# A change to a kernel

A Trainium2 kernel in raw Bass. Each change is traced through the code before it is run; then its result is given, and at the end why.

## The inputs

From the reference program:

~~~python
D_MODEL = 2048
BATCH = 1
SEQ = 256
DEPTH = 1
D_CONV = 512
N_CONV_GROUPS = 4
D_ATT = 1024
N_HEADS = 8
HEAD_DIM = 128
D_CFM = 512
N_CFM_GROUPS = 4
D_MIX = D_CONV + D_ATT + D_CFM
D_IN = 3 * D_CONV + 3 * D_ATT + 2 * D_CFM
SHORT_CONV_W = 3
CFM_CONV_W = 31
MOBA_BLOCK = 256
MOBA_TOPK = 3
Q_CHUNK = 64
N_GROUPS = 4
EXPERTS_PER_GROUP = 8
N_EXPERTS = N_GROUPS * EXPERTS_PER_GROUP
TOPK_IN_GROUP = 2
D_EXPERT = 512
ROW_BLOCK = 128
EPS = 1e-6
NEG = -1e30
kernel_name = 'hymba_parallel_conv_moba_conformer_hmoe'
_drawn_inputs = setup_inputs
def setup_inputs(seed: int = 0) -> dict:
    key = jax.random.key(seed)
    ks = jax.random.split(key, 20)
    L, D = DEPTH, D_MODEL
    def nrm(k, shape, scale):
        return jax.random.normal(k, shape, jnp.float32) * scale
    return {
        'x': nrm(ks[0], (BATCH, SEQ, D), 1.0),
        'norm1_g': 1.0 + nrm(ks[1], (L, D), 0.01),
        'w_in': nrm(ks[2], (L, D, D_IN), D ** -0.5),
        'conv_a_w': nrm(ks[3], (L, SHORT_CONV_W, D_CONV), SHORT_CONV_W ** -0.5),
        'conv_c_w': nrm(ks[4], (L, CFM_CONV_W, D_CFM), CFM_CONV_W ** -0.5),
        'conv_c_b': nrm(ks[5], (L, D_CFM), 0.01),
        'ln_c_g': 1.0 + nrm(ks[6], (L, D_CFM), 0.01),
        'ln_c_b': nrm(ks[7], (L, D_CFM), 0.01),
        'w_out': nrm(ks[8], (L, D_MIX, D), D_MIX ** -0.5),
        'norm2_g': 1.0 + nrm(ks[9], (L, D), 0.01),
        'router_g_w': nrm(ks[10], (L, D, N_GROUPS), D ** -0.5),
        'router_g_b': nrm(ks[11], (L, N_GROUPS), 0.01),
        'router_e_w': nrm(ks[12], (L, D, N_EXPERTS), D ** -0.5),
        'router_e_b': nrm(ks[13], (L, N_EXPERTS), 0.01),
        'w_gate': nrm(ks[14], (L, N_EXPERTS, D, D_EXPERT), D ** -0.5),
        'w_up': nrm(ks[15], (L, N_EXPERTS, D, D_EXPERT), D ** -0.5),
        'w_down': nrm(ks[16], (L, N_EXPERTS, D_EXPERT, D), D_EXPERT ** -0.5),
        'final_g': 1.0 + nrm(ks[17], (D,), 0.01),
    }
def setup_inputs(seed=0):
    import zlib
    import numpy as np
    out = dict(_drawn_inputs(seed))
    spreads = {}
    factors = {'norm1_g': 2.909,
     'conv_c_b': 3.441,
     'ln_c_g': 14.004,
     'ln_c_b': 49.054,
     'norm2_g': 3.218,
     'router_g_b': 8.883,
     'router_e_b': 19.693,
     'final_g': 180.779}
    for name, (base, spread) in spreads.items():
        noise = np.random.default_rng([zlib.crc32(name.encode()), seed]).standard_normal(out[name].shape)
        drawn = base * np.exp(spread * noise) if base else spread * noise
        out[name] = __import__('jax').numpy.asarray(drawn.astype(out[name].dtype))
    for name, factor in factors.items():
        out[name] = (out[name] * factor).astype(out[name].dtype)
    return out
~~~

## The kernel

This version passes the check below. Parts that the changes do not touch are left out, as marked.

~~~python
from contextlib import ExitStack
import concourse.bass as bass
from concourse import mybir
ALU = mybir.AluOpType
ACT = mybir.ActivationFunctionType
AX = mybir.AxisListType
F32 = mybir.dt.float32
F32R = mybir.dt.float32r
I32 = mybir.dt.int32
U32 = mybir.dt.uint32
P = 128
S = 256
T = S // P
D = 2048
C = D // P
NB = 512
# ... lines 17 to 20 left out
GROUPS, PER_GROUP = 4, 8
E = GROUPS * PER_GROUP
SLOTS = 2 * S
OVER = 3
# ... lines 25 to 31 left out
N_FIRST = len(FIRST_BLOCKS)
N_HALVES = N_HEADS // HALF_HEADS
OUT_BLOCK0 = N_FIRST + 3 * N_HALVES
MOE_BLOCK0 = OUT_BLOCK0 + D // NB
# ... lines 36 to 41 left out
def hybrid_moe_program(nc, a, out, y_sorted):
    with ExitStack() as ctx:
        def sb(name, shape, dt=F32):
            return ctx.enter_context(nc.sbuf_tensor(name, shape, dt))
        def sem(name):
            return ctx.enter_context(nc.semaphore(name))
        x_tok = sb("x_tok", [P, T, D])
# ... lines 49 to 53 left out
        ZC = S + TAPS_A - 1
        HCW = S + TAPS_C - 1
        Q0, K0, V0 = 0, HALF_HEADS * S, 2 * HALF_HEADS * S
        CV0 = V0 + T * NB
# ... lines 58 to 62 left out
        zone_u = sb("zone_u", [P, max(Z0 + J * ZC, (C + 1) * SLOTS)])
        def u3(at, a_, b_, pat="p (a b) -> p a b"):
            return zone_u[:, at:at + a_ * b_].rearrange(pat, a=a_)
        hT_hi, hT_lo = (z[:, :].rearrange("p (c s) -> p c s", c=C) for z in (h_hi, h_lo))
        h_tok = u3(0, T, D)
# ... lines 68 to 73 stand in the diff
        sqT = u3(HC0, J, S)
        hcT, zT = u3(HC0, J, HCW), u3(Z0, J, ZC)
        logits, probs = u3(HC0, 2, SOFT), u3(HC0 + 2 * SOFT, 2, SOFT)
        probsT = zone_u[:, HC0 + 4 * SOFT:HC0 + 5 * SOFT]
        x_sorted = u3(0, C, SLOTS)
        x_sorted_pad = zone_u[:, C * SLOTS:C * SLOTS + P]
        win_hi, win_lo = (z[:, 0:C * P].rearrange("p (c n) -> p c n", c=C) for z in (h_hi, h_lo))
# ... lines 81 to 86 stand in the diff
        rstdT = sb("rstdT", [P, S])
# ... lines 88 to 102 stand in the diff
        over = sb("over", [P, 4, E])
        row_of = sb("row_of", [P, E + OVER])
        ramp = sb("ramp", [P, E])
        iota_row = sb("iota_row", [P, SLOTS])
        iota_p = sb("iota_p", [P, 1])
        start_i = sb("start_i", [1, E + OVER + 1], I32)
        over_i = sb("over_i", [1, 2 * OVER], I32)
        row_i = sb("row_i", [P, E + OVER], I32)
        row_now = sb("row_now", [P, 1], I32)
        slot_i = sb("slot_i", [P, 2 * T], I32)
        with ExitStack() as mixers:
            y_hi, y_lo = (mixers.enter_context(nc.sbuf_tensor(n, [P, C * S], F32R)) for n in ("y_hi", "y_lo"))
        y_rows = sb("y_rows", [P, D])
        silu_g = sb("silu_g", [P, NB])
        hidden = sb("hidden", [P, NB])
        final_w = sb("final_w", [P, D])
        yT_hi, yT_lo = (z[:, :].rearrange("p (c s) -> p c s", c=C) for z in (y_hi, y_lo))
        h2_hi, h2_lo = (z[:, :].rearrange("p (t d) -> p t d", t=T) for z in (y_hi, y_lo))
        h2_hi_c, h2_lo_c = (z[:, :].rearrange("p (t k c) -> p t c k", t=T, c=C) for z in (y_hi, y_lo))
        bank = [ctx.enter_context(nc.psum_tensor(f"bank{i}", [P, NB], F32)) for i in range(8)]
        x_loaded = [sem(f"x_loaded{t}") for t in range(T)]
        par_loaded = sem("par_loaded")
        router_loaded = sem("router_loaded")
        w_loaded = [sem(f"w_loaded{m}") for m in range(STAGES)]
        hi_made = sem("hi_made")
        lo_made = sem("lo_made")
# ... lines 129 to 138 stand in the diff
        turned = sem("turned")
        turned_h2 = sem("turned_h2")
        h2_lo_made = sem("h2_lo_made")
# ... lines 142 to 156 left out
        h2_hi_made = sem("h2_hi_made")
# ... lines 158 to 176 left out
        mixed_added = sem("mixed_added")
# ... lines 178 to 188 left out
        tables_ready = sem("tables_ready")
# ... lines 190 to 197 left out
        store_started = sem("store_started")
        rows_free = sem("rows_free")
        fg_loaded = sem("fg_loaded")
# ... lines 201 to 209 stand in the diff
        NMAX, ESUM, ERCP = small[:, 8:12], small[:, 12:16], small[:, 16:20]
        GM, GS, GR, PGRP, KM4 = (col(20 + 2 * i, 2) for i in range(5))
        EM, ES, ER, Q1, Q2, KM8 = (col(30 + 2 * i, 2) for i in range(6))
        GATE1, GATE2, TOP = col(42, 2), col(44, 2), col(46, 2)
        SLOT = small[:, 48:52]
        KOV, NONE = small[:, 52:55], small[:, 55:58]
# ... lines 216 to 218 left out
        CM = C // STAGES
        def chunk(n):
            return n + 1
        def columns(w, c0):
            return [w[:, m * CM:(m + 1) * CM, bass.ds(c0, NB)] for m in range(STAGES)]
# ... lines 224 to 226 left out
        def load(sp, b, chunks):
            for m, src in enumerate(chunks):
                if not (isinstance(b, int) and b == 0):
                    sp.wait_ge(lo_made, chunk(4 * b + (m - 4)))
                dst = stage[m][:, :]
                if len(src.shape) == 3:
                    dst = dst.rearrange("p (c n) -> p c n", c=CM)
                sp.dma_start(dst, src).then_inc(w_loaded[m], 16)
        def split_hi(act, b, br, m):
            act.wait_ge(w_loaded[m], b * 16 + 16)
            if not (isinstance(b, int) and 4 * b + m < PARTS):
                act.wait_ge(used, chunk(4 * b + (m - PARTS)))
            nc.scalar.activation(w_hi[(br + m) % PARTS][:, :], stage[m][:, :], ACT.Copy).then_inc(hi_made, 1)
        def split_lo(dve, b, br, m):
            i = (br + m) % PARTS
            dve.wait_ge(hi_made, chunk(4 * b + m))
            nc.vector.tensor_tensor(w_lo[i][:, :], stage[m][:, :], w_hi[i][:, :].bitcast(F32),
                                    ALU.subtract).then_inc(lo_made, 1)
        def x_sorted_from(first):
            return zone_u[:, bass.ds(first, C * SLOTS)].rearrange("p (c n) -> p c n", c=C)[:, :, 0:P]
        def g_block(e):
            return e * 3 + (MOE_BLOCK0 - 1)
# ... lines 249 to 252 left out
        def _(sp):
            for t in range(T):
                sp.dma_start(x_tok[:, t, :], a["x"][0, t * P:(t + 1) * P, :]).then_inc(x_loaded[t], 16)
            for row, src in ((R_WA, a["conv_a_w"][0]), (R_WC, a["conv_c_w"][0]), (R_CB, a["conv_c_b"]),
                             (R_LG, a["ln_c_g"]), (R_LB, a["ln_c_b"])):
                sp.dma_start(par[row:row + src.shape[0], :], src).then_inc(par_loaded, 16)
            sp.dma_start(g1[:, :], a["norm1_g"][0].rearrange("(p c) -> p c", c=C)).then_inc(par_loaded, 16)
            for n, c0 in enumerate(FIRST_BLOCKS):
                load(sp, n, columns(w_in, c0))
                if n == 0:
# ... lines 263 to 270 stand in the diff
            for b in range(D // NB):
                load(sp, OUT_BLOCK0 + b, columns(w_out, b * NB))
            load(sp, MOE_BLOCK0, expert(0, 0))
            load(sp, MOE_BLOCK0 + 1, expert(1, 0))
            sp.wait_ge(sorted_done, C)
            sp.dma_start(final_w[:, :], a["final_g"].rearrange("(o d) -> o d", o=1).broadcast_to([P, D])).then_inc(fg_loaded, 16)
            with sp.Fori(1, E) as e:
                load(sp, g_block(e), expert(0, e))
                load(sp, g_block(e) + 1, expert(1, e))
                load(sp, g_block(e) + 2, expert(2, e - 1))
            load(sp, g_block(E), expert(2, E - 1))
            sp.wait_ge(tables_ready, 1)
            flag = sp.value_load(over_i[0:1, OVER:OVER + 1], min_val=0, max_val=E)
            with sp.If(flag > 0):
                with sp.Fori(E, E + OVER) as t:
                    e = sp.value_load(over_i[0:1, bass.ds(t - E, 1)], min_val=0, max_val=E - 1)
                    for which in range(3):
                        load(sp, over_block(t) + which, expert(which, e))
            for t in range(T):
                sp.wait_ge(fin_ready, t + 1)
                sp.dma_start(out[t * P:(t + 1) * P, :], x_tok[:, t, :]).then_inc(stored, 16)
            sp.wait_ge(stored, 16 * T)
        @block.gpsimd
        def _(pool):
            step = [0]
            def link(ins):
                step[0] += 1
# ... lines 298 to 303 stand in the diff
                               base=0, pattern=[[-1, P]], channel_multiplier=1).then_inc(consts, 1)
            pool.iota(bias_d[:, 0:P], pattern=[[1, P]], base=0, channel_multiplier=-1,
                      allow_small_or_imprecise_dtypes=True)
# ... lines 307 to 315 left out
            pool.iota(ramp[:, :], pattern=[[-1, E]], base=E, channel_multiplier=0,
                      allow_small_or_imprecise_dtypes=True).then_inc(consts, 1)
            pool.iota(iota_p[:, :], pattern=[[1, 1]], base=0, channel_multiplier=1,
# ... lines 319 to 324 stand in the diff
            def store_rows(t):
                pool.wait_ge(y_act, 2 * t + 4)
                pool.wait_ge(y_dve, 2 * t + 4)
                pool.wait_ge(row_ready, t + 1)
                pool.sem_inc(store_started, 1)
                pool.indirect_dma_start(
                    out=y_sorted, out_offset=bass.IndirectOffsetOnAxis(ap=row_now[:, 0:1], axis=0),
                    in_=y_rows[:, :], in_offset=None, bounds_check=SLOTS - 1, oob_is_err=False).then_inc(y_stored, 16)
                pool.wait_ge(y_stored, 16 * t + 16)
                pool.sem_inc(rows_free, 1)
            pool.wait_ge(tables_ready, 1)
            with pool.Fori(0, E) as e:
                store_rows(e)
            flag = pool.value_load(over_i[0:1, OVER:OVER + 1], min_val=0, max_val=E)
            with pool.If(flag > 0):
                with pool.Fori(E, E + OVER) as t:
                    store_rows(t)
            for t in range(T):
                for k in range(2):
                    pool.indirect_dma_start(
                        out=stage[k * T + t][:, :], out_offset=None, in_=y_sorted,
                        in_offset=bass.IndirectOffsetOnAxis(ap=slot_i[:, k * T + t:k * T + t + 1], axis=0),
                        bounds_check=SLOTS - 1, oob_is_err=True).then_inc(gathered[t], 16)
        @block.scalar
        def _(act):
            step = [0]
            def link(ins):
# ... lines 352 to 357 stand in the diff
            act.wait_ge(mean_sq, 1)
            nc.scalar.activation(RT_, MS, ACT.Sqrt).then_inc(root, 1)
            act.wait_ge(par_loaded, 16 * 6)
# ... lines 361 to 366 left out
            def split_block(b, br, between):
                split_hi(act, b, br, 0)
                split_hi(act, b, br, 1)
                between()
                split_hi(act, b, br, 2)
                split_hi(act, b, br, 3)
            def nothing():
# ... lines 374 to 389 left out
            for j in range(J):
                act.wait_ge(ln_centred, j + 1)
                nc.scalar.activation(sqT[:, j, :], cvT[:, j, :], ACT.Square).then_inc(ln_square, 1)
# ... lines 393 to 395 left out
            with act.Fori(0, N_HALVES) as f:
                b0 = f * 3 + N_FIRST
                def q_out():
                    act.wait_ge(used, chunk(4 * b0 + 3))
                    for j in range(J):
                        nc.scalar.activation(qT[:, j, :], bank[4 + j][:, 0:S], ACT.Copy, scale=float(P) ** -0.5).then_inc(proj_act, 1)
# ... lines 402 to 411 left out
                for h in range(HALF_HEADS):
                    b = h % 2
                    act.wait_ge(neg_max, f * HALF_HEADS + (h + 1))
                    for lo, hi, i in ((0, P, 0), (P, 3 * P, 1)):
                        nc.scalar.activation(probs[:, b, lo:hi], logits[:, b, lo:hi], ACT.Exp,
                                             bias=NMAX[:, 2 * b + i:2 * b + i + 1],
                                             accum_out=ESUM[:, 2 * b + i:2 * b + i + 1]).then_inc(exps, 1)
# ... lines 419 to 423 left out
            for m in range(3):
                split_hi(act, OUT_BLOCK0, OUT_BLOCK0 % 3, m)
            act.wait_ge(ln_eps, 1)
            nc.scalar.activation(rstdT[:, :], rstdT[:, :], ACT.Sqrt).then_inc(ln_root, 1)
            for j in range(J):
                act.wait_ge(ln_scaled, j + 1)
                nc.scalar.activation(cvT[:, j, :], cvT[:, j, :], ACT.Silu, bias=parT[:, j, R_LB:R_LB + 1],
                                     scale=parT[:, j, R_LG:R_LG + 1]).then_inc(ln_out, 1)
            for j in range(J):
# ... lines 433 to 447 stand in the diff
                for i in range(2):
                    nc.scalar.activation(h2T[:, 2 * k + i, :], bank[k % 4][:, i * S:(i + 1) * S], ACT.Copy,
                                         scale=g2[:, 2 * k + i:2 * k + i + 1]).then_inc(turned_act, 1)
            for t in range(T):
                act.wait_ge(h_ready, T + t + 1)
                act.wait_ge(used, chunk(4 * MOE_BLOCK0 - 1))
                nc.scalar.activation(h2_hi[:, t, :], h_tok[:, t, :], ACT.Copy).then_inc(h2_hi_made, 1)
# ... lines 455 to 457 left out
            nc.scalar.activation(r8[:, 1], r8[:, 0], ACT.Exp).then_inc(rt, 1)
# ... lines 459 to 464 left out
            def window(t):
                first = act.value_load(start_i[0:1, bass.ds(t, 1)], min_val=0, max_val=SLOTS)
# ... lines 467 to 469 left out
            def turn_out(t):
                act.wait_ge(hidden_turned, t + 1)
                nc.scalar.activation(hiddenT_hi, bank[2][:, :], ACT.Copy).then_inc(hidden_hi, 1)
            def rows_out(t, down_block):
                act.wait_ge(used, chunk(4 * down_block + 3))
                act.wait_ge(rows_free, t + 1)
# ... lines 476 to 482 stand in the diff
            b = MOE_BLOCK0
            split_hi(act, b, b % 3, 3)
            for m in range(2):
                split_hi(act, b + 1, (b + 1) % 3, m)
            act.wait_ge(used, chunk(4 * b + 3))
            silu_of(0)
            for m in range(2, 4):
                split_hi(act, b + 1, (b + 1) % 3, m)
            act.wait_ge(used, chunk(4 * b + 7))
            window(1)
            def expert_round(e, former_rows):
                b, br = g_block(e), (MOE_BLOCK0 + 2) % 3
                split_hi(act, b, br, 0)
                split_hi(act, b, br, 1)
                if former_rows:
                    rows_out(e - 2, b - 1)
                split_hi(act, b, br, 2)
                split_hi(act, b, br, 3)
                split_hi(act, b + 1, br + 1, 0)
                turn_out(e - 1)
                split_hi(act, b + 1, br + 1, 1)
                split_hi(act, b + 1, br + 1, 2)
                silu_of(e)
                split_hi(act, b + 1, br + 1, 3)
                split_hi(act, b + 2, br + 2, 0)
                split_hi(act, b + 2, br + 2, 1)
                split_hi(act, b + 2, br + 2, 2)
                window(e + 1)
                split_hi(act, b + 2, br + 2, 3)
# ... lines 512 to 524 stand in the diff
                    b, br = over_block(t), OVER_BLOCK0 % 3
                    for m in range(4):
                        split_hi(act, b, br, m)
                    for m in range(3):
                        split_hi(act, b + 1, br + 1, m)
                    silu_of(t)
                    split_hi(act, b + 1, br + 1, 3)
                    split_hi(act, b + 2, br + 2, 0)
                    split_hi(act, b + 2, br + 2, 1)
                    turn_out(t)
                    split_hi(act, b + 2, br + 2, 2)
                    window(t + 1)
# ... lines 537 to 546 stand in the diff
            step = [0]
            def link(ins):
                step[0] += 1
                ins.then_inc(dve_step, 1)
                dve.wait_ge(dve_step, step[0])
            V = nc.vector
            def rstd_of(n):
                dve.wait_ge(sum_sq, 2 * n)
                V.tensor_scalar(MS, SS, 1.0 / D, EPS, ALU.mult, ALU.add).then_inc(mean_sq, 1)
                dve.wait_ge(root, n)
                link(V.reciprocal(RSTD, RT_))
            rstd_of(1)
            for t in range(T):
                V.tensor_scalar(h_tok[:, t, :], x_tok[:, t, :], RSTD[:, t:t + 1], None, ALU.mult).then_inc(h_ready, 1)
# ... lines 561 to 570 left out
            def split_block(b, br, between=None):
                for m in range(4):
                    split_lo(dve, b, br, m)
                    if between is not None:
                        between(m)
            def gated(m):
# ... lines 577 to 583 left out
                for j in range(J):
                    V.tensor_scalar(cvT[:, j, :], hcT[:, j, 0:S], parT[:, j, R_WC:R_WC + 1],
                                    parT[:, j, R_CB:R_CB + 1], ALU.mult, ALU.add).then_inc(conv_tap, 1)
            def taps(first, last):
                with dve.Fori(first, last) as i:
                    for j in range(J):
                        dve.wait_ge(conv_tap, i * J + (j + 1 - J))
                        V.scalar_tensor_tensor(cvT[:, j, :], hcT[:, j, bass.ds(i, S)], parT[:, j, bass.ds(i + R_WC, 1)],
                                               cvT[:, j, :], ALU.mult, ALU.add).then_inc(conv_tap, 1)
# ... lines 593 to 621 left out
            V.engine_nop().then_inc(conv_done, 1)
# ... lines 623 to 627 left out
            for j in range(J):
                V.scalar_tensor_tensor(cvT[:, j, :], bank[4][:, 0:S], -1.0 / NB, cvT[:, j, :], ALU.mult,
                                       ALU.add).then_inc(ln_centred, 1)
            for j in range(J):
                dve.wait_ge(y_hi_made, j + 1)
                V.tensor_tensor(yT_lo[:, j, :], tmpT[:, j, :], yT_hi[:, j, :].bitcast(F32), ALU.subtract).then_inc(ya_ready, 1)
            dve.wait_ge(ln_var, 1)
            V.tensor_scalar(rstdT[:, :], bank[5][:, 0:S], 1.0 / NB, EPS, ALU.mult, ALU.add).then_inc(ln_eps, 1)
            dve.wait_ge(consts, CONSTS)
            with dve.Fori(0, N_HALVES) as f:
# ... lines 638 to 644 left out
                def out_lo(h):
                    dve.wait_ge(y_hi_made, f * HALF_HEADS + (J + h + 1))
                    at = bass.ds(f * HALF_HEADS + (J + h), 1)
                    V.tensor_tensor(yT_lo[:, at, :].rearrange("p a s -> p (a s)"), bank[3][:, 0:S],
                                    yT_hi[:, at, :].bitcast(F32).rearrange("p a s -> p (a s)"),
                                    ALU.subtract).then_inc(att_copied, 1)
# ... lines 651 to 672 left out
            for m in range(3):
                split_lo(dve, OUT_BLOCK0, OUT_BLOCK0 % 3, m)
# ... lines 675 to 678 left out
            for j in range(J):
                dve.wait_ge(y_hi_made, J + N_HEADS + j + 1)
                V.tensor_tensor(yT_lo[:, 3 * J + j, :], cvT[:, j, :], yT_hi[:, 3 * J + j, :].bitcast(F32),
                                ALU.subtract).then_inc(yc_ready, 1)
            split_lo(dve, OUT_BLOCK0, OUT_BLOCK0 % 3, 3)
            def add_mixed(b):
                dve.wait_ge(used, chunk(4 * (OUT_BLOCK0 + b) + 3))
                for t in range(T):
                    at = x_tok[:, t, b * NB:(b + 1) * NB]
                    V.tensor_tensor(at, at, bank[2 * b + t][:, :], ALU.add).then_inc(mixed_added, 1)
# ... lines 689 to 709 stand in the diff
            def spread(v, n):
                return v.unsqueeze(2).broadcast_to([P, T, n])
            link(V.tensor_reduce(GM, lgrp, AX.X, ALU.max))
            V.tensor_tensor(r4[:, 0], lgrp, spread(GM, GROUPS), ALU.subtract).then_inc(rt_in, 1)
            dve.wait_ge(rt, 1)
            link(V.tensor_reduce(GS, r4[:, 1], AX.X, ALU.add))
            link(V.reciprocal(GR, GS))
            link(V.tensor_tensor(r4[:, 1], r4[:, 1], spread(GR, GROUPS), ALU.mult))
            link(V.tensor_reduce(PGRP, r4[:, 1], AX.X, ALU.max))
            def first_max(dst, vals, top, key, km, n):
                link(V.tensor_tensor(key, vals, spread(top, n), ALU.is_equal))
                link(V.tensor_tensor(key, key, ramp[:, E - n:E].unsqueeze(1).broadcast_to([P, T, n]), ALU.mult))
                link(V.tensor_reduce(km, key, AX.X, ALU.max))
                link(V.tensor_tensor(dst, key, spread(km, n), ALU.is_equal))
            first_max(r4[:, 3], r4[:, 1], PGRP, r4[:, 2], KM4, GROUPS)
            for t in range(T):
                link(V.tensor_tensor(r32[:, 0, t, :].rearrange("p (g e) -> p g e", g=GROUPS),
                                     lg[:, t, GROUPS:].rearrange("p (g e) -> p g e", g=GROUPS),
                                     r4[:, 3, t, :].unsqueeze(2).broadcast_to([P, GROUPS, PER_GROUP]), ALU.mult))
                link(V.tensor_reduce(r8[:, 2, t, :], r32[:, 0, t, :].rearrange("p (g e) -> p e g", g=GROUPS), AX.X, ALU.add))
            link(V.tensor_reduce(EM, r8[:, 2], AX.X, ALU.max))
            V.tensor_tensor(r8[:, 0], r8[:, 2], spread(EM, PER_GROUP), ALU.subtract).then_inc(rt_in, 1)
            dve.wait_ge(rt, 2)
            link(V.tensor_reduce(ES, r8[:, 1], AX.X, ALU.add))
            link(V.reciprocal(ER, ES))
            link(V.tensor_tensor(r8[:, 1], r8[:, 1], spread(ER, PER_GROUP), ALU.mult))
            link(V.tensor_reduce(Q1, r8[:, 1], AX.X, ALU.max))
            first_max(r8[:, 3], r8[:, 1], Q1, r8[:, 2], KM8, PER_GROUP)
            link(V.scalar_tensor_tensor(r8[:, 1], r8[:, 3], -2.0, r8[:, 1], ALU.mult, ALU.add))
            link(V.tensor_reduce(Q2, r8[:, 1], AX.X, ALU.max))
            first_max(r8[:, 4], r8[:, 1], Q2, r8[:, 2], KM8, PER_GROUP)
            link(V.tensor_tensor(TOP, Q1, Q2, ALU.add))
# ... lines 742 to 746 left out
            for k in range(2):
                for t in range(T):
                    link(V.tensor_tensor(chosen[:, k, t, :].rearrange("p (g e) -> p g e", g=GROUPS),
# ... lines 750 to 755 stand in the diff
                link(V.tensor_tensor(r32[:, k], chosen[:, k], posv, ALU.mult))
                link(V.tensor_reduce(SLOT[:, k * T:(k + 1) * T], r32[:, k], AX.X, ALU.add))
            dve.wait_ge(consts, CONSTS + 1)
            for t in range(T):
                link(V.tensor_scalar(pick[:, t, :], iota_row[:, :], SLOT[:, t:t + 1], None, ALU.is_equal))
                V.scalar_tensor_tensor(pick[:, t, :], iota_row[:, :], SLOT[:, T + t:T + t + 1], pick[:, t, :].bitcast(F32), ALU.is_equal,
                                       ALU.add).then_inc(pick_ready, 1)
            link(V.tensor_copy(slot_i[:, :], SLOT))
            link(V.memset(starts[:, E + OVER:], 0.0))
# ... lines 765 to 796 stand in the diff
                first = dve.value_load(start_i[0:1, bass.ds(t, 1)], min_val=0, max_val=SLOTS)
                dve.wait_ge(win_hi_made, t + 1)
                V.tensor_tensor(win_lo, x_sorted_from(first), win_hi.bitcast(F32), ALU.subtract).then_inc(win_ready, 1)
# ... lines 800 to 802 left out
            def turn_out(t):
                dve.wait_ge(hidden_hi, t + 1)
                V.tensor_tensor(hiddenT_lo, bank[2][:, :], hiddenT_hi.bitcast(F32), ALU.subtract).then_inc(hiddenT_ready, 1)
            def rows_out(t, down_block):
                dve.wait_ge(used, chunk(4 * down_block + 3))
                dve.wait_ge(rows_free, t + 1)
# ... lines 809 to 819 stand in the diff
            def expert_round(e, former_rows):
                b, br = g_block(e), (MOE_BLOCK0 + 2) % 3
                split_lo(dve, b, br, 0)
                split_lo(dve, b, br, 1)
                if former_rows:
                    rows_out(e - 2, b - 1)
                split_lo(dve, b, br, 2)
                split_lo(dve, b, br, 3)
                split_lo(dve, b + 1, br + 1, 0)
                turn_out(e - 1)
                for m in range(1, 4):
                    split_lo(dve, b + 1, br + 1, m)
                for m in range(3):
                    split_lo(dve, b + 2, br + 2, m)
                window(e + 1)
                hidden_of(e)
                split_lo(dve, b + 2, br + 2, 3)
# ... lines 837 to 847 stand in the diff
            with dve.If(flag > 0):
                with dve.Fori(E, E + OVER) as t:
                    b, br = over_block(t), OVER_BLOCK0 % 3
                    split_block(b, br)
                    split_block(b + 1, br + 1)
                    dve.wait_ge(used, chunk(4 * b + 7))
                    hidden_of(t)
                    split_lo(dve, b + 2, br + 2, 0)
                    split_lo(dve, b + 2, br + 2, 1)
                    turn_out(t)
                    split_lo(dve, b + 2, br + 2, 2)
                    window(t + 1)
                    split_lo(dve, b + 2, br + 2, 3)
                    rows_out(t, b + 2)
            for t in range(T):
                dve.wait_ge(gathered[t], 32)
# ... lines 864 to 876 stand in the diff
        def _(pe):
            M = nc.tensor
            def turn_all(base, even):
                for k in range(C // 2):
# ... lines 881 to 887 left out
                    for i in range(2):
                        for t in range(T):
                            ins = M.transpose(bank[k % 4][:, i * S + t * P:i * S + (t + 1) * P],
                                              h_tok_c[:, t, 2 * k + i, :], ident[:, :])
# ... lines 892 to 897 left out
            pe.wait_ge(h_ready, T)
# ... lines 899 to 908 left out
            def channels(b, br, banks):
                for m in range(STAGES):
                    hi, lo = parts(b, br, m)
# ... lines 912 to 917 left out
            def rows(b, br, banks, left_hi, left_lo, before_chunk=None):
                for m in range(STAGES):
                    if before_chunk is not None:
                        before_chunk(m)
                    hi, lo = parts(b, br, m)
# ... lines 923 to 946 left out
            with pe.Fori(0, N_HALVES) as f:
# ... lines 948 to 952 left out
                def score(h):
                    if h >= 2:
                        pe.wait_ge(neg_max, g + (h - 1))
                    dst = bank[6 + h % 2]
                    M.matmul(dst[:, 0:P], qT[:, h, 0:P], kT[:, h, 0:P], start=True, stop=True)
                    M.matmul(dst[:, P:3 * P], qT[:, h, P:S], kT[:, h, :], start=True, stop=True).then_inc(scores, 1)
# ... lines 959 to 962 left out
                for h in range(HALF_HEADS):
# ... lines 964 to 973 left out
                    M.matmul(bank[3][:, 0:P], v_tok[:, 0, hd], probsT[:, 0:P], start=True, stop=True)
                    M.matmul(bank[3][:, P:S], v_tok[:, 0, hd], probsT[:, P:2 * P], start=True, stop=False)
                    M.matmul(bank[3][:, P:S], v_tok[:, 1, hd], probsT[:, 2 * P:3 * P], start=False, stop=True).then_inc(att_out, 1)
# ... lines 977 to 981 left out
            for i in range(D // NB):
                b = OUT_BLOCK0 + i
                rows(b, b % 3, bank[2 * i:2 * i + 2], yT_hi, yT_lo, yc_there if i == 0 else None)
            pe.wait_ge(mixed_added, 2 * (D // NB))
            pe.wait_ge(h_ready, 2 * T)
# ... lines 987 to 999 stand in the diff
            for t in range(T):
                ins = M.matmul(bank[5][0:E, 0:P], chosen[:, 2, t, :], ones[:, :], start=(t == 0), stop=(t == T - 1))
            ins.then_inc(cnt_done, 1)
            pe.wait_ge(cnt_copied, 1)
            for t in range(T):
                dst = bank[4][:, 128 + t * E:128 + (t + 1) * E]
                M.matmul(dst, before[:, :], chosen[:, 2, t, :], start=True, stop=False)
                for tt in range(t):
                    M.matmul(dst, ones[:, :], chosen[:, 2, tt, :], start=False, stop=False)
                M.matmul(dst, cntT, before[0:E, 0:E], start=False, stop=True)
            M.matmul(bank[4][:, 192:192 + E], cntT, before[0:E, 0:E], start=True, stop=True)
            for t in range(T):
                ins = M.matmul(bank[4][:, 224:224 + E], ones[:, :], chosen[:, 2, t, :], start=(t == 0), stop=(t == T - 1))
            ins.then_inc(pos_done, 1)
            pe.wait_ge(pick_ready, T)
            pe.wait_ge(h2_lo_made, T)
# ... lines 1016 to 1032 left out
            def down(t, b, br):
                pe.wait_ge(hiddenT_ready, t + 1)
                for j in range(J):
                    hi, lo = parts(b, br, j)
# ... lines 1037 to 1059 left out
            pe.wait_ge(tables_ready, 1)
# ... lines 1061 to 1086 left out
~~~

## The check

Each version is built for the chip and then run in the instruction-level simulator with its race detector on. The run must end, and the outputs must be finite and agree with the reference within bounds. A version can fail by a data race, a semaphore race, a deadlock, NaN or inf, wrong values, a read of memory that it has not written, or a refusal by the build. The simulator fills memory that was never written with NaN and refuses most reads of bytes that still belong to an earlier tile.

## Change 1, to the kernel above

~~~diff
--- before.py
+++ after.py
@@ -68,6 +68,8 @@
         h_tok_c = zone_u[:, 0:T * D].rearrange("p (t k c) -> p t c k", t=T, c=C)
         h2T = u3(T * D, C, S)
         par = zone_u[0:N_PAR, T * D:T * D + NB]
+        rg = zone_u[:, T * D + NB:T * D + NB + C * GROUPS]
+        re = zone_u[:, T * D + 2 * NB:T * D + 2 * NB + C * E]
         qT, kT = u3(Q0, HALF_HEADS, S), u3(K0, HALF_HEADS, S)
         v_tok = u3(V0, T, NB)
         cvT, tmpT = u3(CV0, J, S), u3(TMP0, J, S)
@@ -81,6 +83,7 @@
         hiddenT_hi, hiddenT_lo = (z[:, C * P:C * P + NB] for z in (h_hi, h_lo))
         pick = h_hi[:, C * P + NB:C * P + NB + T * SLOTS].rearrange("p (t n) -> p t n", t=T)
         ident = sb("ident", [P, P])
+        warm = sb("warm", [1, 1])
         ones = sb("ones", [P, P])
         before = sb("before", [P, P])
         bias_d = sb("bias_d", [P, 3 * P])
@@ -88,15 +91,15 @@
         parT = sb("parT", [P, J, N_PAR])
         g1 = sb("g1", [P, C])
         g2 = sb("g2", [P, C])
-        rg = sb("rg", [P, C * GROUPS])
-        re = sb("re", [P, C * E])
-        rbias = sb("rbias", [1, GROUPS + E])
+        rw = sb("rw", [P, C, GROUPS + E])
+        rbias = sb("rbias", [GROUPS + E, 1])
         small = sb("small", [P, 64])
         lg = sb("lg", [P, T, GROUPS + E])
         r4 = sb("r4", [P, 4, T, GROUPS])
         r8 = sb("r8", [P, 6, T, PER_GROUP])
         r32 = sb("r32", [P, 4, T, E])
         chosen = sb("chosen", [P, 3, T, E])
+        logitsT = zone_u[0:GROUPS + E, C * SLOTS + 2 * P:C * SLOTS + 2 * P + S]
         cntT = zone_u[0:E, C * SLOTS + P:C * SLOTS + 2 * P]
         starts = sb("starts", [P, E + OVER + 1])
         counts = sb("counts", [P, E + OVER])
@@ -129,10 +132,16 @@
         used = sem("used")
         consts = sem("consts")
         pads = sem("pads")
+        rw_ready = sem("rw_ready")
+        lt_done = sem("lt_done")
+        lt_copied = sem("lt_copied")
+        starts_ready = sem("starts_ready")
         pool_step = sem("pool_step")
         par_turned = sem("par_turned")
         par_ready = sem("par_ready")
         sum_sq = sem("sum_sq")
+        sq_made = sem("sq_made")
+        warm_set = sem("warm_set")
         mean_sq = sem("mean_sq")
         root = sem("root")
         h_ready = sem("h_ready")
@@ -201,9 +210,11 @@
         slot_ready = sem("slot_ready")
         gathered = [sem(f"gathered{t}") for t in range(T)]
         fin_ms = sem("fin_ms")
+        fin_added = sem("fin_added")
         fin_root = sem("fin_root")
         fin_ready = sem("fin_ready")
         stored = sem("stored")
+        sq_parts = sb("sq_parts", [P, T, D // NB])
         def col(i, n=1):
             return small[:, i:i + n]
         SS, MS, RT_, RSTD = col(0, 2), col(2, 2), col(4, 2), col(6, 2)
@@ -263,8 +274,8 @@
                     sp.dma_start(g2[:, :], a["norm2_g"][0].rearrange("(p c) -> p c", c=C)).then_inc(router_loaded, 16)
                     sp.dma_start(rg[:, :], a["router_g_w"][0].rearrange("(p c) g -> p (c g)", c=C)).then_inc(router_loaded, 16)
                     sp.dma_start(re[:, :], a["router_e_w"][0].rearrange("(p c) g -> p (c g)", c=C)).then_inc(router_loaded, 16)
-                    sp.dma_start(rbias[:, 0:GROUPS], a["router_g_b"]).then_inc(router_loaded, 16)
-                    sp.dma_start(rbias[:, GROUPS:], a["router_e_b"]).then_inc(router_loaded, 16)
+                    sp.dma_start(rbias[0:GROUPS, :], a["router_g_b"].rearrange("o g -> g o")).then_inc(router_loaded, 16)
+                    sp.dma_start(rbias[GROUPS:, :], a["router_e_b"].rearrange("o g -> g o")).then_inc(router_loaded, 16)
             with sp.Fori(0, N_HALVES) as f:
                 for m, c0 in enumerate((COL_Q, COL_K, COL_V)):
                     load(sp, f * 3 + (N_FIRST + m), columns(w_in, f * NB + c0))
@@ -298,6 +309,7 @@
                 ins.then_inc(pool_step, 1)
                 pool.wait_ge(pool_step, step[0])
             pool.sem_inc(rows_free, 1)
+            pool.memset(warm[:, :], 1.0).then_inc(warm_set, 1)
             pool.memset(ones[:, :], 1.0).then_inc(consts, 1)
             link(pool.memset(ident[:, :], 0.0))
             pool.affine_select(out=ident[:, :], in_=ident[:, :], compare_op=ALU.not_equal, fill=1.0,
@@ -319,6 +331,10 @@
                       allow_small_or_imprecise_dtypes=True).then_inc(consts, 1)
             pool.iota(iota_row[:, :], pattern=[[1, SLOTS]], base=0, channel_multiplier=0,
                       allow_small_or_imprecise_dtypes=True).then_inc(consts, 1)
+            pool.wait_ge(router_loaded, 16 * 5)
+            pool.tensor_copy(rw[:, :, 0:GROUPS], rg.rearrange("p (c g) -> p c g", c=C)).then_inc(rw_ready, 1)
+            pool.tensor_copy(rw[:, :, GROUPS:], re.rearrange("p (c g) -> p c g", c=C)).then_inc(rw_ready, 1)
+            pool.wait_ge(rw_ready, 2)
             pool.wait_ge(turned, C // 2)
             pool.memset(zT[:, :, 0:TAPS_A - 1], 0.0).then_inc(pads, 1)
             pool.memset(hcT[:, :, 0:TAPS_C - 1], 0.0).then_inc(pads, 1)
@@ -352,6 +368,9 @@
                 step[0] += 1
                 ins.then_inc(act_step, 1)
                 act.wait_ge(act_step, step[0])
+            act.wait_ge(warm_set, 1)
+            nc.scalar.activation(warm[:, :], warm[:, :], ACT.Sqrt).then_inc(warm_set, 1)
+            act.wait_ge(warm_set, 2)
             for t in range(T):
                 act.wait_ge(x_loaded[t], 16)
                 nc.scalar.activation(h_tok[:, t, :], x_tok[:, t, :], ACT.Square, accum_out=SS[:, t:t + 1]).then_inc(sum_sq, 1)
@@ -433,15 +452,20 @@
                 act.wait_ge(ln_out, j + 1)
                 nc.scalar.activation(yT_hi[:, 3 * J + j, :], cvT[:, j, :], ACT.Copy).then_inc(y_hi_made, 1)
             split_hi(act, OUT_BLOCK0, OUT_BLOCK0 % 3, 3)
-            for b in range(OUT_BLOCK0 + 1, MOE_BLOCK0):
-                split_block(b, b % 3, nothing)
+            nc.scalar.activation(warm[:, :], warm[:, :], ACT.Sqrt)
+            def squares(b):
+                for t in range(T):
+                    act.wait_ge(mixed_added, 2 * b + t + 1)
+                    nc.scalar.activation(zone_u[:, (2 * b + t) * NB:(2 * b + t + 1) * NB], x_tok[:, t, b * NB:(b + 1) * NB],
+                                         ACT.Square, accum_out=sq_parts[:, t, b:b + 1]).then_inc(sq_made, 1)
+            for b in range(1, D // NB):
+                split_block(OUT_BLOCK0 + b, (OUT_BLOCK0 + b) % 3, (lambda: squares(b - 2)) if b > 1 else nothing)
+            for b in range(D // NB - 2, D // NB):
+                squares(b)
+            act.wait_ge(mean_sq, 2)
+            nc.scalar.activation(RT_, MS, ACT.Sqrt).then_inc(root, 1)
             for m in range(PARTS):
                 split_hi(act, MOE_BLOCK0, MOE_BLOCK0 % 3, m)
-            for t in range(T):
-                act.wait_ge(mixed_added, 2 * (D // NB) - T + t + 1)
-                nc.scalar.activation(zone_u[:, t * D:(t + 1) * D], x_tok[:, t, :], ACT.Square, accum_out=SS[:, t:t + 1]).then_inc(sum_sq, 1)
-            act.wait_ge(mean_sq, 2)
-            nc.scalar.activation(RT_, MS, ACT.Sqrt).then_inc(root, 1)
             act.wait_ge(router_loaded, 16 * 5)
             for k in range(1, C // 2, 2):
                 act.wait_ge(turned, C // 2 + k + 1)
@@ -476,7 +500,7 @@
                 for i in range(2):
                     nc.scalar.activation(y_rows[:, i * NB:(i + 1) * NB], bank[4 + i][:, :], ACT.Copy).then_inc(y_act, 1)
             act.sem_inc(y_act, 2)
-            act.wait_ge(tables_ready, 1)
+            act.wait_ge(starts_ready, 1)
             act.wait_ge(sorted_dve, C // 2)
             act.wait_ge(sorted_act, C // 2)
             window(0)
@@ -512,13 +536,14 @@
             expert_round(1, False)
             with act.Fori(2, E) as e:
                 expert_round(e, True)
+            split_hi(act, g_block(E), g_block(E) % 3, 0)
+            turn_out(E - 1)
             rows_out(E - 2, g_block(E) - 1)
-            for m in range(2):
-                split_hi(act, g_block(E), g_block(E) % 3, m)
-            turn_out(E - 1)
-            for m in range(2, 4):
+            for m in range(1, 4):
                 split_hi(act, g_block(E), g_block(E) % 3, m)
             rows_out(E - 1, g_block(E))
+            nc.scalar.activation(warm[:, :], warm[:, :], ACT.Sqrt)
+            act.wait_ge(tables_ready, 1)
             flag = act.value_load(over_i[0:1, OVER:OVER + 1], min_val=0, max_val=E)
             with act.If(flag > 0):
                 with act.Fori(E, E + OVER) as t:
@@ -537,10 +562,10 @@
                     split_hi(act, b + 2, br + 2, 3)
                     rows_out(t, b + 2)
             for t in range(T):
-                act.wait_ge(fin_ms, 2 * t + 1)
+                act.wait_ge(fin_added, t + 1)
                 nc.scalar.activation(zone_u[:, t * D:(t + 1) * D], x_tok[:, t, :], ACT.Square,
                                      accum_out=SS[:, t:t + 1]).then_inc(fin_root, 1)
-                act.wait_ge(fin_ms, 2 * t + 2)
+                act.wait_ge(fin_ms, t + 1)
                 nc.scalar.activation(RT_[:, t:t + 1], MS[:, t:t + 1], ACT.Sqrt).then_inc(fin_root, 1)
         @block.vector
         def _(dve):
@@ -689,21 +714,21 @@
             for b in range(1, D // NB):
                 split_block(OUT_BLOCK0 + b, (OUT_BLOCK0 + b) % 3, lambda m: add_mixed(b - 1) if m == 1 else None)
             add_mixed(D // NB - 1)
+            dve.wait_ge(sq_made, 2 * (D // NB))
+            V.tensor_reduce(SS, sq_parts[:, :, :], AX.X, ALU.add).then_inc(sum_sq, T)
+            rstd_of(2)
+            for t in range(T):
+                V.tensor_scalar(h_tok[:, t, :], x_tok[:, t, :], RSTD[:, t:t + 1], None, ALU.mult).then_inc(h_ready, 1)
             for m in range(PARTS):
                 split_lo(dve, MOE_BLOCK0, MOE_BLOCK0 % 3, m)
-            rstd_of(2)
-            for t in range(T):
-                V.tensor_scalar(h_tok[:, t, :], x_tok[:, t, :], RSTD[:, t:t + 1], None, ALU.mult).then_inc(h_ready, 1)
             dve.wait_ge(router_loaded, 16 * 5)
             for k in range(0, C // 2, 2):
                 dve.wait_ge(turned, C // 2 + k + 1)
                 for i in range(2):
                     V.tensor_scalar(h2T[:, 2 * k + i, :], bank[k % 4][:, i * S:(i + 1) * S],
                                     g2[:, 2 * k + i:2 * k + i + 1], None, ALU.mult).then_inc(turned_h2, 1)
-            for t in range(T):
-                dve.wait_ge(h2_hi_made, t + 1)
-                V.tensor_tensor(h2_lo[:, t, :], h_tok[:, t, :], h2_hi[:, t, :].bitcast(F32),
-                                ALU.subtract).then_inc(h2_lo_made, 1)
+            dve.wait_ge(lt_done, 1)
+            V.tensor_scalar(logitsT, bank[5][0:GROUPS + E, 0:S], rbias[:, 0:1], None, ALU.add).then_inc(lt_copied, 1)
             dve.wait_ge(routed, 1)
             link(V.tensor_copy(lg[:, :, :], bank[4][:, 0:T * (GROUPS + E)].rearrange("p (t n) -> p t n", t=T)))
             lgrp = lg[:, :, 0:GROUPS]
@@ -750,6 +775,10 @@
                                          r4[:, 3, t, :].unsqueeze(2).broadcast_to([P, GROUPS, PER_GROUP]),
                                          r8[:, 3 + k, t, :].unsqueeze(1).broadcast_to([P, GROUPS, PER_GROUP]), ALU.mult))
             V.tensor_tensor(chosen[:, 2], chosen[:, 0], chosen[:, 1], ALU.add).then_inc(chosen_ready, 1)
+            for t in range(T):
+                dve.wait_ge(h2_hi_made, t + 1)
+                V.tensor_tensor(h2_lo[:, t, :], h_tok[:, t, :], h2_hi[:, t, :].bitcast(F32),
+                                ALU.subtract).then_inc(h2_lo_made, 1)
             dve.wait_ge(pos_done, 1)
             posv = bank[4][:, 128:128 + T * E].rearrange("p (t e) -> p t e", t=T)
             for k in range(2):
@@ -765,32 +794,10 @@
             link(V.tensor_copy(starts[:, 0:E], bank[4][:, 192:192 + E]))
             link(V.tensor_copy(counts[:, 0:E], bank[4][:, 224:224 + E]))
             V.memset(x_sorted_pad, 0.0)
+            V.tensor_copy(start_i[:, 0:E], starts[0:1, 0:E]).then_inc(starts_ready, 1)
             for c in range(0, C, 2):
                 dve.wait_ge(sorted_done, c + 1)
                 V.tensor_scalar(x_sorted[:, c, :], bank[c % 4][:, :], g2[:, c:c + 1], None, ALU.mult).then_inc(sorted_dve, 1)
-            link(V.tensor_scalar(over[:, 0, :], counts[:, 0:E], float(P), None, ALU.is_gt))
-            link(V.tensor_tensor(over[:, 0, :], over[:, 0, :], ramp[:, :], ALU.mult))
-            link(V.tensor_scalar(over[:, 3, :], starts[:, 0:E], float(P), None, ALU.add))
-            for i in range(OVER):
-                link(V.tensor_reduce(KOV[:, i:i + 1], over[:, 0, :], AX.X, ALU.max))
-                link(V.tensor_scalar(over[:, 1, :], ramp[:, :], KOV[:, i:i + 1], None, ALU.is_equal))
-                link(V.tensor_tensor(over[:, 2, :], over[:, 1, :], over[:, 3, :], ALU.mult))
-                link(V.tensor_reduce(starts[:, E + i:E + i + 1], over[:, 2, :], AX.X, ALU.add))
-                link(V.tensor_tensor(over[:, 2, :], over[:, 1, :], counts[:, 0:E], ALU.mult))
-                link(V.tensor_reduce(counts[:, E + i:E + i + 1], over[:, 2, :], AX.X, ALU.add))
-                link(V.scalar_tensor_tensor(over[:, 0, :], over[:, 0, :], KOV[:, i:i + 1], over[:, 0, :],
-                                            ALU.is_lt, ALU.mult))
-            link(V.tensor_scalar(counts[:, E:], counts[:, E:], -float(P), None, ALU.add))
-            link(V.tensor_scalar(row_of[:, :], counts[:, :], iota_p[:, 0:1], float(4 * SLOTS), ALU.is_le, ALU.mult))
-            link(V.tensor_tensor(row_of[:, :], row_of[:, :], starts[:, 0:E + OVER], ALU.add))
-            link(V.tensor_scalar(row_of[:, :], row_of[:, :], iota_p[:, 0:1], None, ALU.add))
-            link(V.tensor_copy(row_i[:, :], row_of[:, :]))
-            link(V.tensor_copy(start_i[:, :], starts[0:1, :]))
-            link(V.tensor_scalar(NONE, KOV, -1.0, float(E), ALU.mult, ALU.add))
-            link(V.tensor_scalar(NONE, NONE, float(E - 1), None, ALU.min))
-            link(V.tensor_copy(over_i[:, 0:OVER], NONE[0:1, :]))
-            link(V.tensor_copy(over_i[:, OVER:2 * OVER], KOV[0:1, :]))
-            V.engine_nop().then_inc(tables_ready, 1)
             dve.wait_ge(sorted_act, C // 2)
             dve.wait_ge(sorted_dve, C // 2)
             def window(t):
@@ -809,11 +816,36 @@
                 V.tensor_copy(row_now[:, :], row_i[:, bass.ds(t, 1)]).then_inc(row_ready, 1)
                 for i in range(2, 4):
                     V.tensor_copy(y_rows[:, i * NB:(i + 1) * NB], bank[4 + i][:, :]).then_inc(y_dve, 1)
+            def make_tables():
+                link(V.tensor_scalar(over[:, 0, :], counts[:, 0:E], float(P), None, ALU.is_gt))
+                link(V.tensor_tensor(over[:, 0, :], over[:, 0, :], ramp[:, :], ALU.mult))
+                link(V.tensor_scalar(over[:, 3, :], starts[:, 0:E], float(P), None, ALU.add))
+                for i in range(OVER):
+                    link(V.tensor_reduce(KOV[:, i:i + 1], over[:, 0, :], AX.X, ALU.max))
+                    link(V.tensor_scalar(over[:, 1, :], ramp[:, :], KOV[:, i:i + 1], None, ALU.is_equal))
+                    link(V.tensor_tensor(over[:, 2, :], over[:, 1, :], over[:, 3, :], ALU.mult))
+                    link(V.tensor_reduce(starts[:, E + i:E + i + 1], over[:, 2, :], AX.X, ALU.add))
+                    link(V.tensor_tensor(over[:, 2, :], over[:, 1, :], counts[:, 0:E], ALU.mult))
+                    link(V.tensor_reduce(counts[:, E + i:E + i + 1], over[:, 2, :], AX.X, ALU.add))
+                    link(V.scalar_tensor_tensor(over[:, 0, :], over[:, 0, :], KOV[:, i:i + 1], over[:, 0, :],
+                                                ALU.is_lt, ALU.mult))
+                link(V.tensor_scalar(counts[:, E:], counts[:, E:], -float(P), None, ALU.add))
+                link(V.tensor_scalar(row_of[:, :], counts[:, :], iota_p[:, 0:1], float(4 * SLOTS), ALU.is_le, ALU.mult))
+                link(V.tensor_tensor(row_of[:, :], row_of[:, :], starts[:, 0:E + OVER], ALU.add))
+                link(V.tensor_scalar(row_of[:, :], row_of[:, :], iota_p[:, 0:1], None, ALU.add))
+                link(V.tensor_copy(row_i[:, :], row_of[:, :]))
+                V.tensor_copy(start_i[:, E:], starts[0:1, E:])
+                link(V.tensor_scalar(NONE, KOV, -1.0, float(E), ALU.mult, ALU.add))
+                link(V.tensor_scalar(NONE, NONE, float(E - 1), None, ALU.min))
+                link(V.tensor_copy(over_i[:, 0:OVER], NONE[0:1, :]))
+                link(V.tensor_copy(over_i[:, OVER:2 * OVER], KOV[0:1, :]))
+                V.engine_nop().then_inc(tables_ready, 1)
             dve.sem_inc(y_dve, 2)
             window(0)
             b = MOE_BLOCK0
             split_lo(dve, b, b % 3, 3)
             split_block(b + 1, (b + 1) % 3)
+            make_tables()
             dve.wait_ge(used, chunk(4 * b + 7))
             hidden_of(0)
             window(1)
@@ -837,11 +869,10 @@
             expert_round(1, False)
             with dve.Fori(2, E) as e:
                 expert_round(e, True)
+            split_lo(dve, g_block(E), g_block(E) % 3, 0)
+            turn_out(E - 1)
             rows_out(E - 2, g_block(E) - 1)
-            for m in range(2):
-                split_lo(dve, g_block(E), g_block(E) % 3, m)
-            turn_out(E - 1)
-            for m in range(2, 4):
+            for m in range(1, 4):
                 split_lo(dve, g_block(E), g_block(E) % 3, m)
             rows_out(E - 1, g_block(E))
             flag = dve.value_load(over_i[0:1, OVER:OVER + 1], min_val=0, max_val=E)
@@ -864,13 +895,13 @@
                 link(V.scalar_tensor_tensor(x_tok[:, t, :], stage[t][:, :], GATE1[:, t:t + 1],
                                             x_tok[:, t, :], ALU.mult, ALU.add))
                 V.scalar_tensor_tensor(x_tok[:, t, :], stage[T + t][:, :], GATE2[:, t:t + 1],
-                                       x_tok[:, t, :], ALU.mult, ALU.add).then_inc(fin_ms, 1)
+                                       x_tok[:, t, :], ALU.mult, ALU.add).then_inc(fin_added, 1)
+            dve.wait_ge(fg_loaded, 16)
+            for t in range(T):
                 dve.wait_ge(fin_root, 2 * t + 1)
                 V.tensor_scalar(MS[:, t:t + 1], SS[:, t:t + 1], 1.0 / D, EPS, ALU.mult, ALU.add).then_inc(fin_ms, 1)
                 dve.wait_ge(fin_root, 2 * t + 2)
                 link(V.reciprocal(RSTD[:, t:t + 1], RT_[:, t:t + 1]))
-                if t == 0:
-                    dve.wait_ge(fg_loaded, 16)
                 V.scalar_tensor_tensor(x_tok[:, t, :], x_tok[:, t, :], RSTD[:, t:t + 1], final_w[:, :],
                                        ALU.mult, ALU.mult).then_inc(fin_ready, 1)
         @block.tensor
@@ -987,13 +1018,14 @@
             turn_all(C // 2, turned_h2)
             pe.wait_ge(turned_h2, C // 2)
             pe.wait_ge(turned_act, C // 2 + C // 2)
+            pe.wait_ge(rw_ready, 2)
             W = GROUPS + E
-            for t in range(T):
-                for lo, n, w in ((0, GROUPS, rg), (GROUPS, E, re)):
-                    dst = bank[4][:, t * W + lo:t * W + lo + n]
-                    for c in range(C):
-                        M.matmul(dst, h2T[:, c, t * P:(t + 1) * P], w[:, c * n:(c + 1) * n], start=(c == 0), stop=False)
-                    ins = M.matmul(dst, ones[0:1, :], rbias[:, lo:lo + n], start=False, stop=True)
+            for c in range(C):
+                ins = M.matmul(bank[5][0:W, 0:S], rw[:, c, :], h2T[:, c, :], start=(c == 0), stop=(c == C - 1))
+            ins.then_inc(lt_done, 1)
+            pe.wait_ge(lt_copied, 1)
+            for t in range(T):
+                ins = M.transpose(bank[4][:, t * W:(t + 1) * W], logitsT[:, t * P:(t + 1) * P], ident[0:W, 0:W])
             ins.then_inc(routed, 1)
             pe.wait_ge(chosen_ready, 1)
             pe.wait_ge(consts, CONSTS)
~~~

### Trace

1. Hunks in order.
- `rg`, `re` become views of `zone_u` at 4608..4672 and 5120..5632.
- New `warm` [1,1], `rw` [P,16,36], `rbias` turned to [36,1], `logitsT` at `zone_u` 8448..8704.
- New semaphores `rw_ready`, `lt_done`, `lt_copied`, `starts_ready`, `sq_made`, `warm_set`, `fin_added`.
- New tensor `sq_parts` [P,2,4], allocated after `stored`.
- SP: bias loads transposed. Pool: `warm` memset, two copies into `rw`.
- ACT: warm Sqrts, per-block `squares`, wait on `starts_ready`, tail reordered, final waits changed.
- DVE: SS reduced from `sq_parts`, h_tok earlier, `logitsT`, `h2_lo` later, tables moved to `make_tables`, tail and final loops reordered.
- PE: router matmul into bank 5, transposes into bank 4.

2. Router data. DMAs counted on `router_loaded` are g2, rg, re and two biases: 5, matching `16 * 5`. `rw[:, c, :]` holds rg columns 4c..4c+3 and re columns 32c..32c+31, as the former slices did. Pool copies SBUF to SBUF, legal, and `pool.wait_ge(rw_ready, 2)` precedes its pad memsets. Do other writers of the bytes at 4608 and 5120 wait for those copies? TMP0, HC0 and the consumers of `pads` are left out, so this stays open.

3. Router arithmetic. The output `bank[5][0:36, 0:256]` is 1 KiB per partition, inside one bank. `lt_done` orders DVE's read and `lt_copied` orders the transposes. Bank 5's earlier reader is closed by `pe.wait_ge(mixed_added, 2 * (D // NB))`. `logitsT` ends at 8704, which equals (C+1)*SLOTS; `cntT` ends at 8448 and h2T at 8192. The bias is a [36,1] per-partition scalar, loaded before DVE's `router_loaded` wait. This closes.

4. `warm`. The Pool memset brings `warm_set` to 1 and the first Sqrt to 2, both waited. Does the last Sqrt read the middle one's result too early? ACT passes `act.wait_ge(mean_sq, 2)` in between; that follows DVE's wait on `sq_made` 8, produced by later ACT instructions on its strict FIFO. This closes.

5. `squares`, counts. `add_mixed(b)` brings `mixed_added` to 2b+1 and 2b+2; ACT waits for exactly these. At ACT loop trip b=1 nothing is called; b=2 runs squares(0), b=3 runs squares(1), then squares(2) and squares(3). `sq_made` ends at 8, DVE's wait. No cycle: add_mixed(0) sits in DVE's trip b=1. The outputs fill `zone_u` 0..4096; cvT was last read by DVE before add_mixed(0). The lambda runs in its own trip, so late binding is harmless. `sum_sq` goes 2 then 4. The Trainium skill's main page (Key Constraints) says compute semaphores increment by 1; `then_inc(sum_sq, T)` uses 2. Whether the builder objects is not shown, and no verdict rests on it.

6. Where does `sq_parts` live? `y_hi, y_lo` are allocated inside `with ExitStack() as mixers:`, each C*S*4 = 16384 bytes per partition, and that stack closes at once. The following SBUF tensors reuse the space: `y_rows` 8192, `silu_g` 2048, `hidden` 2048, `final_w` 8192, total 20480 bytes. The code treats the space as shared: `final_w` is loaded only after `sp.wait_ge(sorted_done, C)`. Only semaphores and PSUM banks are printed between `final_w` and `sq_parts`. Counted from the start of `y_hi`, `sq_parts` therefore occupies 20480..20512. `y_lo` covers 16384..32768, so the new tensor lies at `y_lo` bytes 4096..4128, elements 1024..1031. In `yT_lo` (c s, S=256) that is c=4, columns 0..7. Any placement in the freed 32 KiB after those 20 KiB, within the remaining 12 KiB, meets `y_lo`.

7. Is `yT_lo` dead when `sq_parts` is written? PE runs `rows(b, b % 3, bank[2 * i:2 * i + 2], yT_hi, yT_lo, ...)` for i = 0..3, four output blocks, each contracting all 16 channel chunks. ACT's squares(0) runs after split_hi of OUT_BLOCK0+2, chunk 1. That split waited for `used` of chunk 4(OUT_BLOCK0+2)+1-3, which is chunk 2 of block OUT_BLOCK0+1. `mixed_added` 1 only proves that block OUT_BLOCK0 is finished. PE's chunk 1 of blocks +2 and +3, which holds c=4, still has to read the bytes. ACT then executes `accum_out=sq_parts[:, t, b:b + 1]` with t=0, b=0, writing element 1024 of `y_lo`.

8. Can another wait order them? PE's block +2 waits for weight parts, not for `sq_made`; nothing printed in PE waits on `sq_made`. ACT's next wait on `used` in split_hi chunk 2 comes after the writes are issued. For block +3 the order is at best write before read, with sums of squares (near 512 or more) sitting where residuals belong. For block +2 neither order is established: PE's read of `yT_lo` c=4 and ACT's write are concurrent. squares(1) repeats this against block +3. A data race, with corrupted mixed values for tokens 0..7 behind it.

9. Later uses of the same bytes. `h2_lo` is written after `dve.wait_ge(sq_made, 8)` and, in `rstd_of(2)`, the wait on `sum_sq` 4, which the reduce raises, so that side is ordered. The fault is only on the `yT_lo` side.

10. Tables. `start_i[:, 0:E]` precedes `starts_ready`; DVE's own window(0) is covered by its wait on `sorted_dve`. ACT's window(E) reads `start_i[E]`; its earlier `used` waits depend on `lo_made` increments after `make_tables`. PE keeps `pe.wait_ge(tables_ready, 1)`. If it stands before the first expert block, DVE's `split_block(b + 1, ...)` ahead of `make_tables` would need PE progress and a cycle would form. Its neighbours are left out, so this stays open; it would be met after step 8 in any case.

11. Tail and end. turn_out(E-1) now precedes rows_out(E-2); PE's matching order is left out. In the final part, `fin_added` reaches 1, 2; `fin_root` 1..4; `fin_ms` 1, 2; each matches its wait, with no cycle.

12. Weighing. The first fault is in the output projection: `sq_parts`, allocated in the space released by `mixers`, is written by ACT while PE still reads `yT_lo`. The missing order holds on every schedule, and the detector should report it before any wrong output is compared. The possible PE cycle and the `zone_u` overlay rank below. The expected result is a data race.

Verdict before the run: it fails with a data race (chance of passing: 6 in 100).

### Result

The version failed with a data race.

~~~text
RaceCondition: Single-core race (core 0)
READ(y_lo) without proper synchronization with prior op WRITE(sq_parts) which is Activation instruction #157, but this READ is only synchronized with Activation instructions through #156.
Prior Instruction I-941 : ACT Activation wait:S[mixed_added]>=1 out=[dt.float32@zone_u_set:[[8704, 128], [1, 512]], dt.float32@sq_parts_set:[[8, 128], [1, 1]]] in=[dt.float32@x_tok_set:[[4096, 128], [1, 512]], 0, 1, 0] func=ActivationFunctionType.Square  update:S[sq_made]++1
Current Instruction I-4939 :  PE Matmult out=[dt.float32@bank4_set:[[512, 128], [1, 512]]] in=[dt.float32r@w_hi2_set:[[2048, 128], [1, 512]], dt.float32r@y_lo_set+1024:[[4096, 128], [1, 128]]] start_tensor_calc=False stop_tensor_calc=False tile_size=(128, 128) tile_position=(0, 0) 
~~~

## Trying a fix

Steps 6 to 8 found it: ACT's squares(0) write to `sq_parts` (`mixed_added` >= 1) races PE's read at `y_lo` element 1024. The allocation must stay outside the space released by `mixers`; placing it beside `slot_i` keeps the per-block sums.

~~~diff
--- before.py
+++ after.py
@@ -114,4 +114,5 @@
         row_now = sb("row_now", [P, 1], I32)
         slot_i = sb("slot_i", [P, 2 * T], I32)
+        sq_parts = sb("sq_parts", [P, T, D // NB])
         with ExitStack() as mixers:
             y_hi, y_lo = (mixers.enter_context(nc.sbuf_tensor(n, [P, C * S], F32R)) for n in ("y_hi", "y_lo"))
@@ -215,5 +216,4 @@
         fin_ready = sem("fin_ready")
         stored = sem("stored")
-        sq_parts = sb("sq_parts", [P, T, D // NB])
         def col(i, n=1):
             return small[:, i:i + n]
~~~

`sq_parts` now lies below `y_hi` and `y_lo`, so it shares no bytes with them or their successors. It adds 32 bytes per partition to the peak, while `rbias` shrank from 144 bytes to 4. No semaphore changes. The remaining risk is a fault that the race hid: the left-out PE position of `tables_ready`, or PE's order at the reordered tail, could deadlock. Both positions are likely compatible, so a pass is expected. Chance of passing: 83 in 100.

The patched version passed the check.

The pass confirms that separate bytes below `y_hi` and `y_lo` close the reported race and fit; the patched version was not run on a chip. This cures the fault and gives up only 32 bytes per partition. The cause's "must stay outside" is too strong: running `squares` only after the last output block would also serve, at the price of its overlap. The forecast guessed at left-out PE lines; no deadlock appeared.

## Why change 1 failed

The deciding rule comes from the code and the message: a tensor placed in released space may be written only after the old tensor's last access to the shared bytes, counted up to its next rewrite of them, has ended. Before the change, the tensors placed there were first written late; `final_w`, for one, waits for `sorted_done`.

A chip would be harmed (not run). Block i=3 waits for weight splits that ACT issues after `squares(0)`, so it reads a sum of squares where a residual belongs.

The trace in hindsight. Steps 6 and 7 decided it: the placement and the reader in the third output block.

Step 8 is false in "corrupted mixed values for tokens 0..7". `squares(3)` waits for `mixed_added` 7, after block i=3 is finished, so columns 3 and 7 are written too late to harm. Tokens 0 and 4 are certain, and 1, 2, 5 and 6 possible.

Step 6 assumed no SBUF tensor in the left-out lines, and step 7 took `PARTS` as 3 from a left-out line. The message bears out the placement.

The patched version keeps the router copies of step 2, the `sum_sq` increment by T of step 5, the table order of step 10 and the tail order of step 11, so those doubts close for the check.

To carry over. When a change allocates a new tensor after a released allocation scope, add up the bytes to find which old tensor it overlays, then check that its first write is ordered after that tensor's last access to the shared bytes, and, if that tensor is rewritten later, that the new tensor's writes and reads lie in order between the accesses before that rewrite and the rewrite.
